# A change to a kernel

A Trainium2 kernel in Tile for eight cores. Each change is traced through the code before it is run; then its result is given, and at the end why.

## The inputs

From the reference program:

~~~python
D_MODEL = 2048
BATCH = 1
SEQ = 256
DEPTH = 1
N_META = 16
CHUNK = 64
MIX_WIDTH = D_MODEL
GLA_WIDTH = MIX_WIDTH // 2
POOL_WIDTH = MIX_WIDTH - GLA_WIDTH
GLA_HEADS = 4
GLA_DV = GLA_WIDTH // GLA_HEADS
GLA_DK = GLA_DV // 2
GLA_KW = GLA_HEADS * GLA_DK
GATE_RANK = 16
GATE_TAU = 16.0
POOL_WINDOWS = (2, 4, 8, 16)
POOL_GROUPS = len(POOL_WINDOWS)
POOL_GC = POOL_WIDTH // POOL_GROUPS
D_FF = 4 * D_MODEL
EPS = 1e-6
SPLIT_POINTS = (
    GLA_KW,
    2 * GLA_KW,
    2 * GLA_KW + GLA_WIDTH,
    2 * GLA_KW + 2 * GLA_WIDTH,
    2 * GLA_KW + 2 * GLA_WIDTH + GATE_RANK,
)
D_IN = 2 * GLA_KW + 2 * GLA_WIDTH + GATE_RANK + POOL_WIDTH
kernel_name = "hybrid_gla_multiscale_pool_meta"
_drawn_inputs = setup_float32
def setup_float32(seed: int = 0) -> dict:
    key = jax.random.key(0)
    ks = jax.random.split(key, 16)
    f32 = jnp.float32
    nrm = lambda k, shape, s: jax.random.normal(k, shape, f32) * s
    return {
        "x": nrm(ks[0], (BATCH, SEQ, D_MODEL), 1.0),
        "meta_tokens": nrm(ks[1], (N_META, D_MODEL), 1.0),
        "norm1_w": 1.0 + nrm(ks[2], (DEPTH, D_MODEL), 0.02),
        "w_in": nrm(ks[3], (DEPTH, D_MODEL, D_IN), D_MODEL ** -0.5),
        "gate_w2": nrm(ks[4], (DEPTH, GATE_RANK, GLA_KW), GATE_RANK ** -0.5),
        "gate_b": nrm(ks[5], (DEPTH, GLA_KW), 0.1),
        "gla_norm_w": 1.0 + nrm(ks[6], (DEPTH, GLA_DV), 0.02),
        "pool_w": nrm(ks[7], (DEPTH, POOL_GROUPS, POOL_GC, POOL_GC), POOL_GC ** -0.5),
        "pool_scale": 1.0 + nrm(ks[8], (DEPTH, POOL_WIDTH), 0.1),
        "w_out": nrm(ks[9], (DEPTH, MIX_WIDTH, D_MODEL), MIX_WIDTH ** -0.5),
        "norm2_w": 1.0 + nrm(ks[10], (DEPTH, D_MODEL), 0.02),
        "mlp_w1": nrm(ks[11], (DEPTH, D_MODEL, D_FF), D_MODEL ** -0.5),
        "mlp_w2": nrm(ks[12], (DEPTH, D_FF, D_MODEL), D_FF ** -0.5),
        "final_norm_w": 1.0 + nrm(ks[13], (D_MODEL,), 0.02),
    }
def setup_float32(seed=0):
    import zlib
    import numpy as np
    out = dict(_drawn_inputs(seed))
    spreads = {}
    factors = {'norm1_w': 3.012,
     'gate_b': 3.486,
     'gla_norm_w': 20.308,
     'norm2_w': 10.806,
     'final_norm_w': 21.343,
     'pool_scale': 3.202}
    for name, (base, spread) in spreads.items():
        noise = np.random.default_rng([zlib.crc32(name.encode()), seed]).standard_normal(out[name].shape)
        drawn = base * np.exp(spread * noise) if base else spread * noise
        out[name] = __import__('jax').numpy.asarray(drawn.astype(out[name].dtype))
    for name, factor in factors.items():
        out[name] = (out[name] * factor).astype(out[name].dtype)
    return out
def setup_inputs():
    return {k: jnp.asarray(v).astype(jnp.bfloat16) for k, v in setup_float32(0).items()}
~~~

## The kernel

This version passes the check below.

~~~python
import math
import ml_dtypes
import numpy as np
from concourse import mybir, bass
F32 = mybir.dt.float32
BF = mybir.dt.bfloat16
I32 = mybir.dt.int32
ALU = mybir.AluOpType
ACTF = mybir.ActivationFunctionType
AX = mybir.AxisListType
GROUPS = [list(range(8))]
EPS = 1e-6
D = 2048
KT = 16
def input_shard_spec():
    ax = ("core_a", "core_b", "hbm")
    head = ("core_a", "core_b")
    return {
        "gate_w2": (None, None, head),
        "gate_b": (None, head),
        "gla_norm_w": (None, "hbm"),
        "pool_w": (None, head, "hbm", None),
        "pool_scale": (None, head),
        "w_out": (None, None, ax),
        "norm2_w": (None, ax),
        "mlp_w1": (None, None, ax),
        "mlp_w2": (None, ax, None),
        "final_norm_w": (ax,),
    }
def _tables():
    ident = np.eye(128, dtype=np.float32)
    causal = (np.arange(128)[:, None] <= np.arange(128)[None, :]).astype(np.float32)
    sel8 = np.zeros((128, 16), np.float32)
    for p in range(128):
        sel8[p, p // 8] = 1.0
    common = np.concatenate([ident, causal, sel8], axis=1)
    per = np.zeros((8, 128, 258), np.float32)
    per16 = np.zeros((8, 16, 128), np.float32)
    for pid in range(8):
        w = (2, 4, 8, 16)[pid // 2]
        cur = np.zeros((128, 128), np.float32)
        prev = np.zeros((128, 128), np.float32)
        for t in range(128):
            for u in range(t - w + 1, t + 1):
                if u >= 0:
                    cur[u, t] += 1.0 / w
                else:
                    prev[128 + u, t] += 1.0 / w
            cur[t, t] -= 1.0
        per[pid, :, 0:128] = cur
        per[pid, :, 128:256] = prev
        per[pid, :, 256 + pid // 4] = 1.0
        per16[pid] = prev[112:128]
    return common.astype(ml_dtypes.bfloat16), per.astype(ml_dtypes.bfloat16), per16.astype(ml_dtypes.bfloat16)
def kernel(tc, ins, outs):
    nc = tc.nc
    x, meta, w_in = ins["x"], ins["meta_tokens"], ins["w_in"]
    out = outs[0]
    common_np, per_np, per16_np = _tables()
    c_tab = nc.inline_tensor(common_np, name="common_table")
    p_tab = nc.inline_tensor(per_np, name="core_table")
    p16_tab = nc.inline_tensor(per16_np, name="meta_table")
    from contextlib import ExitStack
    with ExitStack() as es:
        W = es.enter_context(tc.sbuf_pool(name="w", bufs=1))
        psT = es.enter_context(tc.psum_pool(name="psT", bufs=4))
        psA = es.enter_context(tc.psum_pool(name="psA", bufs=4))
        def sb(shape, dt, name, tag=None):
            return W.tile(shape, dt, name=name, tag=tag or name)
        def ptf(shape, name):
            return psT.tile(shape, F32, name=name, tag="T")
        def pt(shape, dt, name):
            return psT.tile(shape, dt, name=name, tag="T")
        def pa(shape, name):
            return psA.tile(shape, F32, name=name, tag="A")
        NB = 4
        C0 = 192
        NR = [144, 128]
        COL = [0, 144]
        poolG = [sb([128, 8, 256], BF, f"poolG{b}") for b in range(2)]
        glaG = [sb([128, 8, 130], BF, f"glaG{b}") for b in range(2)]
        hG = [sb([128, 8, 258], BF, f"hG{b}") for b in range(2)]
        rG = [[sb([128, 8, 64], BF, f"rG{b}_{j}") for j in range(NB)] for b in range(2)]
        fG = [[sb([128, 8, C0], BF, f"fGa{b}"), sb([128, 8, 260 - C0], BF, f"fGb{b}")] for b in range(2)]
        pP = [sb([128, 16, NR[b]], BF, f"pP{b}") for b in range(2)]
        rA = [sb([128, 8, NR[b]], BF, f"rA{b}") for b in range(2)]
        rB = [sb([128, 8, NR[b]], BF, f"rB{b}") for b in range(2)]
        shared = [t[:] for t in rA + rB + poolG + glaG + hG + rG[0] + rG[1] + fG[0] + fG[1]]
        cc = es.enter_context(tc.collective(replica_groups=GROUPS, shared_outs=shared, sems=22))
        es.enter_context(tc.manual_schedule())
        sems = list(cc.sems)
        def gather(dst, src):
            s = sems.pop()
            inc = cc.remote_dma_broadcast_einops(dst[:].bitcast(I32), src[:].bitcast(I32), remote_sem=s, repeat="R p f -> S p R f")
            cc.wait_inc(s, inc, acquire=[dst[:]])
        def a2a(dst, src):
            s = sems.pop()
            inc = cc.remote_dma_broadcast_einops(dst[:], src, remote_sem=s, rearrange="R p S c -> S p R c")
            cc.wait_inc(s, inc, acquire=[dst[:]])
        AHEAD = 3
        HOLD_AT = 5
        stream = []
        hold = {}
        def paced(out_, in_):
            d = nc.sync.dma_start(out=out_, in_=in_)
            if len(stream) in hold:
                tc.add_manual_dep(d.ins, hold[len(stream)].ins.name,
                                  mybir.DependencyInfo(mybir.DependencyClass.Sync, mybir.DependencyReason.DATA), reason="exchange first")
            if len(stream) >= AHEAD:
                tc.add_manual_dep(d.ins, stream[-AHEAD].ins.name,
                                  mybir.DependencyInfo(mybir.DependencyClass.Sync, mybir.DependencyReason.DATA), reason="pace")
            stream.append(d)
        ctab = sb([128, 272], BF, "ctab")
        xb = [sb([128, D], BF, f"x{b}") for b in range(2)]
        xm = sb([16, D], BF, "xm")
        xm8 = sb([128, 256], BF, "xm8")
        n1r = sb([16, 128], BF, "n1r")
        wg = sb([128, KT, 16], BF, "wg")
        win = sb([128, KT, 512], BF, "win")
        gw2 = sb([16, 128], BF, "gw2")
        gbr = sb([1, 128], BF, "gbr")
        vecs = sb([5, 128], BF, "vecs")
        ptab = sb([128, 258], BF, "ptab")
        tprev16 = sb([16, 128], BF, "ptab16")
        pw = sb([128, 256], BF, "pw")
        wv = w_in[0].rearrange("(k p) c -> p k c", p=128)
        nc.scalar.dma_start(out=ctab[:], in_=c_tab[:, :])
        nc.scalar.dma_start(out=n1r[:], in_=ins["norm1_w"][0, :].rearrange("(k p) -> k p", p=128))
        nc.scalar.dma_start(out=xm8[:], in_=meta[:, :].rearrange("r (c f) -> (r c) f", f=256))
        nc.scalar.preload_act_table_set("natural_log_exp_and_others")
        def load_x(b):
            for hf in range(2):
                nc.sync.dma_start(out=xb[b][:, hf * 1024:hf * 1024 + 1024], in_=x[0, b * 128:b * 128 + 128, hf * 1024:hf * 1024 + 1024])
        load_x(0)
        nc.sync.dma_start(out=xm[:], in_=meta[:, :])
        pid = nc.sync.partition_id()
        col = pid * 512 + (pid + 2) // 8 * 16
        def load_win(k0, k1):
            nc.sync.dma_start(out=win[:, k0:k1, :], in_=wv[:, k0:k1, bass.ds(col, 512)])
        load_win(0, 4)
        nc.sync.dma_start(out=wg[:], in_=wv[:, :, 3072:3088])
        load_win(4, 9)
        nc.sync.dma_start(out=gw2[:], in_=ins["gate_w2"][0, :, :])
        nc.sync.dma_start(out=gbr[:], in_=ins["gate_b"][:, :])
        load_win(9, 14)
        load_win(14, 16)
        nc.sync.dma_start(out=ptab[:], in_=p_tab[bass.ds(pid, 1), :, :].rearrange("a p c -> p (a c)"))
        nc.sync.dma_start(out=tprev16[:], in_=p16_tab[bass.ds(pid, 1), :, :].rearrange("a p c -> p (a c)"))
        nc.sync.dma_start(out=vecs[0:1, :], in_=ins["gla_norm_w"][:, :])
        nc.sync.dma_start(out=vecs[1:3, :], in_=ins["pool_scale"][0, :].rearrange("(a p) -> a p", p=128))
        nc.sync.dma_start(out=vecs[3:5, :], in_=ins["norm2_w"][0, :].rearrange("(a p) -> a p", p=128))
        load_x(1)
        nc.sync.dma_start(out=pw[:], in_=ins["pool_w"][0, 0, :, :])
        wo = sb([128, 16, 256], BF, "wo")
        wov = ins["w_out"][0].rearrange("(k p) c -> p k c", p=128)
        xr = sb([128, 2, 256], BF, "xr")
        fnw = sb([128, 256], BF, "fnw")
        fnws = sb([128, 256], F32, "fnws")
        w1 = [sb([128, KT, 256], BF, f"w1_{i}") for i in range(4)]
        w1v = ins["mlp_w1"][0].rearrange("(k p) c -> p k c", p=128)
        w2 = [sb([128, 2, D], BF, f"w2_{i}") for i in range(2)]
        w2v = ins["mlp_w2"][0].rearrange("(m p) c -> p m c", p=128)
        def load_w2(i, dst):
            for m in range(2):
                for c in range(0, D, 1024):
                    paced(dst[:, m, c:c + 1024], w2v[:, 2 * i + m, c:c + 1024])
        def load_weights():
            paced(xr[:], x[0].rearrange("(b p) c -> p b c", p=128)[:, :, bass.ds(pid * 256, 256)])
            for k in (8, 12, 0, 4):
                paced(wo[:, k:k + 4], wov[:, k:k + 4])
            for i in range(4):
                for k in range(0, KT, 4):
                    paced(w1[i][:, k:k + 4], w1v[:, k:k + 4, i * 256:(i + 1) * 256])
            for i in range(2):
                load_w2(i, w2[i])
        zero = sb([128, 256], BF, "zero")
        nc.vector.memset(zero[:], 0.0)
        def warm(n):
            ps = pt([128, 256], F32, "warm")
            for _ in range(n):
                nc.tensor.matmul(ps[:], zero[:, 0:128], zero[:], start=True, stop=True)
        onesf = sb([128, 128], F32, "onesf")
        nc.gpsimd.memset(onesf[:], 1.0)
        onesb = sb([128, 272], BF, "onesb")
        nc.gpsimd.memset(onesb[:], 1.0)
        epsb = {}
        for n_ in (256, D):
            epsb[n_] = sb([128, 1], F32, f"eps{n_}")
            nc.gpsimd.memset(epsb[n_][:], n_ * EPS)
        sT = [sb([128, 128], BF, f"sT{b}") for b in range(2)]
        for b in range(2):
            nc.gpsimd.memset(sT[b][:], 0.0)
        ident = ctab[:, 0:128]
        identf = sb([128, 128], F32, "identf")
        causal = sb([128, 128], I32, "causal")
        sel8 = sb([128, 16], F32, "sel8")
        nc.gpsimd.tensor_copy(sel8[:], ctab[:, 256:272])
        nc.gpsimd.tensor_copy(identf[:], ident)
        nc.gpsimd.tensor_copy(causal[:], ctab[:, 128:256])
        b80 = sb([128, 1], F32, "b80")
        nc.gpsimd.memset(b80[:], 80.0)
        tcur, tprev = ptab[:, 0:128], ptab[:, 128:256]
        flags = sb([128, 2], F32, "flags")
        mIb = [sb([128, 128], BF, f"mI{i}") for i in range(2)]
        mI = [t[:] for t in mIb]
        def half_selectors():
            nc.gpsimd.tensor_copy(flags[:], ptab[:, 256:258])
            for i in range(2):
                nc.gpsimd.tensor_scalar(out=mI[i], in0=ident, scalar1=flags[:, i:i + 1], scalar2=None, op0=ALU.mult)
        def vec_cols(src, n, name, scale=1.0):
            ps = pt([128, 16], BF, "psvec")
            nc.tensor.transpose(ps[:, 0:n], src[0:n, :], ident[0:n, 0:n])
            t = sb([128, n], F32, name)
            nc.vector.tensor_scalar(out=t[:], in0=ps[:, 0:n], scalar1=scale, scalar2=None, op0=ALU.mult)
            return t
        xT = sb([128, KT, 272], BF, "xT")
        junk = sb([128, D], BF, "junk")
        R = sb([128, 272], F32, "R")
        rm = sb([16, 1], F32, "rm")
        def rsq(dst, src, n):
            nc.scalar.activation(dst, src, ACTF.Ln, bias=epsb[n][0:dst.shape[0], :])
            nc.scalar.activation(dst, dst, ACTF.Exp, scale=-0.5)
        def trans_x(b, half):
            ps = pt([128, 8, 128], BF, "psx")
            for k8 in range(8):
                k = half * 8 + k8
                nc.tensor.transpose(ps[:, k8, :], xb[b][:, k * 128:(k + 1) * 128], ident)
            return ps
        def evac_x(b, half, ps, act=False, q=None):
            c0 = 16 + 128 * b
            if q is not None:
                k0 = 8 * half + 4 * q
                nc.vector.tensor_tensor(out=xT[:, k0:k0 + 4, c0:c0 + 128], in0=ps[:, 4 * q:4 * q + 4],
                                        in1=n1[:, k0:k0 + 4].unsqueeze(2).to_broadcast([128, 4, 128]), op=ALU.mult)
            elif act:
                for k8 in range(8):
                    nc.scalar.activation(xT[:, 8 * half + k8, c0:c0 + 128], ps[:, k8, :], ACTF.Copy, scale=n1[:, 8 * half + k8:8 * half + k8 + 1])
            else:
                nc.vector.tensor_tensor(out=xT[:, 8 * half:8 * half + 8, c0:c0 + 128], in0=ps[:],
                                        in1=n1[:, 8 * half:8 * half + 8].unsqueeze(2).to_broadcast([128, 8, 128]), op=ALU.mult)
        ss = sb([128, 2], F32, "ss")
        rs = sb([128, 2], F32, "rs")
        ssm = sb([128, 1], F32, "ssm")
        rstd = [rs[:, b:b + 1] for b in range(2)]
        def stats(b):
            nc.scalar.activation(junk[:], xb[b][:], ACTF.Square, accum_out=ss[:, b:b + 1])
        def stats_meta():
            nc.scalar.activation(junk[:, 0:256], xm8[:], ACTF.Square, accum_out=ssm[:])
            psz = pt([16, 1], F32, "psz")
            nc.tensor.matmul(psz[:], sel8[:], ssm[:], start=True, stop=True)
            return psz
        def make_R(b):
            ps = pt([128, 144], F32, "psR")
            if b == 0:
                nc.tensor.matmul(ps[:, 0:16], rm[:].to_broadcast([16, 128]), identf[0:16, 0:16], start=True, stop=True)
            nc.tensor.matmul(ps[:, 16:144], rstd[b].to_broadcast([128, 128]), identf[:], start=True, stop=True)
            lo = 16 * b
            nc.vector.tensor_copy(R[:, 16 + 128 * b - 16 + lo:144 + 128 * b], ps[:, lo:144])
        COL = [0, 144]
        def proj_mm(ps, b, blk, k0, k1):
            n, c0 = NR[b], COL[b]
            for k in range(k0, k1):
                nc.tensor.matmul(ps, win[:, k, blk * 128:blk * 128 + 128], xT[:, k, c0:c0 + n], start=(k == 0), stop=(k == KT - 1))
        def send_proj(b, pss):
            n = NR[b]
            pay = pP[b]
            dst = pay[:, 0:8, :].rearrange("p (i d) c -> p i d c", d=2)
            nb = 4 // len(pss)
            for t, ps in enumerate(pss):
                src = ps.unsqueeze(2).to_broadcast([128, nb, 2, n])
                if t % 2 == 0:
                    nc.scalar.copy(dst[:, t * nb:(t + 1) * nb], src)
                else:
                    nc.vector.tensor_copy(dst[:, t * nb:(t + 1) * nb], src)
            a2a(rA[b], pay[:, 0:8, :])
            two = pay[:].rearrange("p (h s two) c -> p h s two c", h=2, two=2)
            last = nc.vector.tensor_copy(two[:, 1, :, 0, :], two[:, 0, :, 0, :])
            a2a(rB[b], pay[:].rearrange("p (s two) c -> p s two c", two=2)[:, :, 0, :])
            return last
        nat_m = sb([16, 256], BF, "nat_m")
        nat = [sb([128, 256], BF, f"nat{b}") for b in range(2)]
        def natural_mm(b, meta_rows=False, pool=None):
            o = 0 if meta_rows else NR[b] - 128
            n = 16 if meta_rows else 128
            ps = (pool or pa)([n, 2, 128], "psn")
            for vi in range(2):
                for i in range(2):
                    nc.tensor.matmul(ps[:, vi, :], rB[b][:, 2 + 4 * vi + i, o:o + n], mI[i], start=(i == 0), stop=(i == 1))
            return ps[:].rearrange("p a c -> p (a c)")
        LNQS = -0.5 * math.log(128.0)
        EQ2 = sb([128, 256], F32, "EQ")
        EK2 = sb([128, 256], F32, "EK")
        EQ = [EQ2[:, 128 * b:128 * b + 128] for b in range(2)]
        EK = [EK2[:, 128 * b:128 * b + 128] for b in range(2)]
        sc = sb([128, 4], F32, "sc")
        bias = sb([128, 4], F32, "bias")
        Em = sb([128, 16], F32, "Em")
        gT = sb([16, 272], BF, "gT")
        glr_m = sb([16, 16], BF, "glr_m")
        glr = sb([128, 2, 16], BF, "glr")
        psgl = {}
        def gate_proj(g):
            n, c0 = (16, 0) if g == 0 else (128, 128 * g - 112)
            psgl[g] = pt([128, 16], F32, "psgl")
            for k in range(KT):
                nc.tensor.matmul(psgl[g][0:n, :], xT[:, k, c0:c0 + n], wg[:, k, :], start=(k == 0), stop=(k == KT - 1))
        def gate_in(b):
            if b == 0:
                nc.vector.tensor_scalar(out=glr_m[:], in0=psgl[0][0:16, :], scalar1=rm[:], scalar2=None, op0=ALU.mult)
            nc.vector.tensor_scalar(out=glr[:, b, :], in0=psgl[1 + b][:], scalar1=rstd[b], scalar2=None, op0=ALU.mult)
            ps = pt([16, 144], BF, "psgT")
            if b == 0:
                nc.tensor.transpose(ps[:, 0:16], glr_m[:], ident[0:16, 0:16])
            nc.tensor.transpose(ps[:, 16:144], glr[:, b, :], ident)
            lo = 16 * b
            nc.vector.tensor_copy(gT[:, COL[b]:COL[b] + NR[b]], ps[:, lo:144])
        ab = sb([128, 272], F32, "ab")
        mn = sb([128, 272], F32, "mn")
        G = sb([128, 272], F32, "G")
        E = sb([128, 2, 256], F32, "E")
        def gates(b):
            cs = slice(COL[b], COL[b] + NR[b])
            pg = pt([128, 144], F32, "pg")[:, 0:NR[b]]
            nc.tensor.matmul(pg, gw2[:], gT[:, cs], start=True, stop=False)
            nc.tensor.matmul(pg, gbr[:], onesb[0:1, 0:NR[b]], start=False, stop=True)
            nc.scalar.activation(ab[:, cs], pg, ACTF.Abs)
            nc.vector.tensor_scalar(out=mn[:, cs], in0=pg, scalar1=0.0, scalar2=None, op0=ALU.min)
            nc.scalar.activation(ab[:, cs], ab[:, cs], ACTF.Exp, scale=-1.0)
            nc.scalar.activation(ab[:, cs], ab[:, cs], ACTF.Ln, bias=1.0)
        def cumulate(b):
            cs = slice(COL[b], COL[b] + NR[b])
            nc.vector.tensor_tensor_scan(out=G[:, cs], data0=mn[:, cs], data1=ab[:, cs],
                                         initial=0.0 if b == 0 else G[:, 143:144], op0=ALU.add, op1=ALU.subtract)
        def decays(b):
            r0, r1, g0 = G[:, 79:80], G[:, 207:208], G[:, 15:16]
            r = (r0, r1)[b]
            nc.gpsimd.tensor_scalar(out=bias[:, 2 * b:2 * b + 1], in0=r, scalar1=1.0 / 16, scalar2=None, op0=ALU.mult)
            nc.gpsimd.tensor_scalar(out=bias[:, 2 * b + 1:2 * b + 2], in0=r, scalar1=-1.0 / 16, scalar2=LNQS, op0=ALU.mult, op1=ALU.add)
            if b == 0:
                nc.gpsimd.tensor_tensor(out=sc[:, 0:1], in0=r0, in1=g0, op=ALU.subtract)
                nc.gpsimd.tensor_scalar(out=Em[:], in0=G[:, 0:16], scalar1=g0, scalar2=None, op0=ALU.subtract)
            else:
                nc.gpsimd.tensor_tensor(out=sc[:, 1:2], in0=r1, in1=r0, op=ALU.subtract)
                nc.gpsimd.tensor_tensor(out=sc[:, 2:3], in0=r1, in1=g0, op=ALU.subtract)
        def expo(b):
            rows = slice(16 + 128 * b, 144 + 128 * b)
            es = slice(128 * b, 128 * b + 128)
            nc.scalar.activation(E[:, 1, es], G[:, rows], ACTF.Exp, scale=-1.0 / 16, bias=bias[:, 2 * b:2 * b + 1])
            nc.scalar.activation(E[:, 0, es], G[:, rows], ACTF.Exp, scale=1.0 / 16, bias=bias[:, 2 * b + 1:2 * b + 2])
            if b == 0:
                nc.scalar.activation(Em[:], Em[:], ACTF.Exp, scale=-1.0 / 16)
                nc.scalar.activation(sc[:, 0:1], sc[:, 0:1], ACTF.Exp, scale=1.0 / 16)
            else:
                nc.scalar.activation(sc[:, 1:3], sc[:, 1:3], ACTF.Exp, scale=1.0 / 16)
            nc.vector.tensor_tensor(out=EK[b], in0=E[:, 1, es], in1=R[:, rows], op=ALU.mult)
            nc.vector.tensor_tensor(out=EQ[b], in0=E[:, 0, es], in1=R[:, rows], op=ALU.mult)
            if b == 0:
                nc.gpsimd.tensor_tensor(out=Em[:], in0=Em[:], in1=R[:, 0:16], op=ALU.mult)
        ppay = [sb([128, 256], BF, f"ppay{b}") for b in range(2)]
        cv = [sb([128, 128], BF, f"cv{b}") for b in range(2)]
        def pool_conv(b):
            ps = pt([128, 128], F32, "psc")
            if b == 0:
                nc.tensor.matmul(ps[:], nat_m[:, 128:256], tprev16, start=True, stop=False)
            else:
                nc.tensor.matmul(ps[:], nat[0][:, 128:256], tprev, start=True, stop=False)
            nc.tensor.matmul(ps[:], nat[b][:, 128:256], tcur, start=False, stop=True)
            nc.vector.tensor_copy(cv[b][:], ps[:])
        def pool_mm(b):
            ps2 = [pa([128, 128], "psp") for _ in range(2)]
            for dh in range(2):
                nc.tensor.matmul(ps2[dh][:], pw[:, dh * 128:(dh + 1) * 128], cv[b][:], start=True, stop=True)
            return ps2
        gpay = [sb([128, 130], BF, f"gpay{b}") for b in range(2)]
        S0 = sb([128, 128], F32, "S0")
        ki = [sb([128, 128], BF, f"ki{b}") for b in range(2)]
        qd = [sb([128, 128], BF, f"qd{b}") for b in range(2)]
        Sb = [sb([128, 128], BF, f"Sb{b}") for b in range(2)]
        ke = sb([128, 16], BF, "ke")
        keT = sb([16, 128], BF, "keT")
        kn = sb([128, 128], BF, "kn")
        rr = [sb([128, 128], F32, f"rr{b}") for b in range(2)]
        er = [sb([128, 128], F32, f"er{b}") for b in range(2)]
        o2 = [sb([128, 128], BF, f"o2{b}") for b in range(2)]
        def keys(b):
            o = NR[b] - 128
            nc.vector.tensor_tensor(out=ki[b][:], in0=rA[b][:, 1, o:o + 128], in1=EK[b], op=ALU.mult)
            nc.vector.tensor_tensor(out=qd[b][:], in0=rA[b][:, 0, o:o + 128], in1=EQ[b], op=ALU.mult)
            if b == 0:
                nc.vector.tensor_tensor(out=ke[:], in0=rA[0][:, 1, 0:16], in1=Em[:], op=ALU.mult)
        def scores(b):
            pss = pt([128, 128], F32, "pss")
            nc.tensor.matmul(pss[:], ki[b][:], qd[b][:], start=True, stop=True)
            nc.vector.copy_predicated(sT[b][:], causal[:], pss[:])
        def meta_keys():
            ps = pt([16, 128], BF, "pske")
            nc.tensor.transpose(ps[:], ke[:], ident)
            nc.vector.tensor_copy(keT[:], ps[:])
        def meta_state():
            ps0 = pt([128, 128], F32, "ps0")
            nc.tensor.matmul(ps0[:], keT[:], nat_m[:, 0:128], start=True, stop=True)
            nc.vector.tensor_scalar(out=Sb[0][:], in0=ps0[:], scalar1=sc[:, 0:1], scalar2=None, op0=ALU.mult)
            return ps0
        def gla_o(b):
            pso = pa([128, 128], "pso")
            nc.tensor.matmul(pso[:], nat[b][:, 0:128], sT[b][:], start=True, stop=False)
            nc.tensor.matmul(pso[:], Sb[b][:], qd[b][:], start=False, stop=True)
            return pso
        def next_state(ps0):
            pskn = pt([128, 128], BF, "pskn")
            nc.tensor.transpose(pskn[:], ki[0][:], ident)
            nc.vector.tensor_copy(kn[:], pskn[:])
            nc.vector.tensor_scalar(out=S0[:], in0=ps0[:], scalar1=sc[:, 2:3], scalar2=None, op0=ALU.mult)
            psd = pt([128, 128], F32, "psd")
            nc.tensor.matmul(psd[:], kn[:], nat[0][:, 0:128], start=True, stop=True)
            nc.vector.scalar_tensor_tensor(out=Sb[1][:], in0=psd[:], scalar=sc[:, 1:2], in1=S0[:], op0=ALU.mult, op1=ALU.add)
        def r_mm(b, pool=None):
            o = NR[b] - 128
            psr = (pool or pa)([128, 128], "psr")
            for i in range(2):
                nc.tensor.matmul(psr[:], mI[i], rB[b][:, 4 + i, o:o + 128], start=(i == 0), stop=(i == 1))
            return psr
        def mix(b, fill):
            psr = r_mm(b, None if b == 0 else ptf)
            psm_ = natural_mm(0, True) if b == 0 else None
            psn = natural_mm(b, pool=None if b == 0 else ptf)
            nc.vector.tensor_tensor(out=rr[b][:], in0=psr[:], in1=R[:, 16 + 128 * b:144 + 128 * b], op=ALU.mult)
            nc.scalar.activation(nat[b][:], psn, ACTF.Copy, scale=rstd[b])
            nc.scalar.activation(er[b][:], rr[b][:], ACTF.Relu, bias=b80[:])
            nc.scalar.activation(er[b][:], er[b][:], ACTF.Exp, scale=-1.0, bias=b80[:])
            nc.scalar.activation(er[b][:], er[b][:], ACTF.Ln, bias=1.0)
            nc.scalar.activation(er[b][:], er[b][:], ACTF.Exp, scale=-1.0)
            if b == 0:
                nc.vector.tensor_scalar(out=nat_m[:], in0=psm_, scalar1=rm[:], scalar2=None, op0=ALU.mult)
            fill(0)
            ps0 = meta_state() if b == 0 else None
            pool_conv(b)
            pso = gla_o(b)
            fill(1)
            ps2 = pool_mm(b)
            nc.vector.tensor_scalar(out=ppay[b][:, 0:128], in0=ps2[0][:], scalar1=vc[:, 1:2], scalar2=None, op0=ALU.mult)
            nc.scalar.activation(ppay[b][:, 128:256], ps2[1][:], ACTF.Copy, scale=vc[:, 2:3])
            gather(poolG[b], ppay[b])
            nc.scalar.activation(o2[b][:], pso[:], ACTF.Square)
            nc.vector.scalar_tensor_tensor(out=rr[b][:], in0=rr[b][:], scalar=glaw[:], in1=er[b][:], op0=ALU.mult, op1=ALU.mult)
            fill(2)
            pq = pt([128, 1], F32, "pq")
            nc.tensor.matmul(pq[:], o2[b][:], onesb[:, 0:1], start=True, stop=True)
            nc.vector.tensor_tensor(out=gpay[b][:, 0:128], in0=pso[:], in1=rr[b][:], op=ALU.mult)
            last = nc.vector.tensor_copy(gpay[b][:, 128:130].bitcast(F32), pq[:])
            gather(glaG[b], gpay[b])
            return ps0, last
        hres = [sb([128, 256], F32, f"hres{b}") for b in range(2)]
        hpay = [sb([128, 258], BF, f"hpay{b}") for b in range(2)]
        ysb = sb([128, 2, 4, 256], BF, "ysum")
        hb = [sb([128, 256], BF, f"hb{b}") for b in range(2)]
        jk = [sb([128, 256], BF, f"jk{b}") for b in range(2)]
        ha = [sb([128, 256], F32, f"ha{b}") for b in range(2)]
        rh = [sb([128, 4], F32, f"rh{b}") for b in range(2)]
        def pool_sum(b):
            pv = poolG[b][:].rearrange("p (g j) c -> p g j c", j=2)
            for g2 in range(2):
                gs = slice(2 * g2, 2 * g2 + 2)
                nc.vector.tensor_tensor(out=ysb[:, b, gs], in0=pv[:, gs, 0, :], in1=pv[:, gs, 1, :], op=ALU.add)
        def wout_pool(b):
            psp = pt([128, 256], F32, "psp2")
            for i in range(8):
                g, dh = i // 2, i % 2
                nc.tensor.matmul(psp[:], ysb[:, b, g, dh * 128:(dh + 1) * 128], wo[:, 8 + i, :], start=(i == 0), stop=(i == 7))
            nc.vector.tensor_tensor(out=hres[b][:], in0=psp[:], in1=xr[:, b, :], op=ALU.add)
        def head_rstd(b):
            ssg = glaG[b][:, :, 128:130].bitcast(F32).rearrange("p (h j) c -> p h (j c)", j=2)
            nc.vector.tensor_tensor(out=rh[b][:], in0=ssg[:, :, 0], in1=ssg[:, :, 1], op=ALU.add)
            rsq(rh[b][:], rh[b][:], 256)
        def wout_gla(b):
            h = hres[b]
            ph = []
            for hd in range(4):
                ph.append((pa if hd < 2 or b == 0 else ptf)([128, 256], "ph"))
                for j in range(2):
                    r = hd * 2 + j
                    nc.tensor.matmul(ph[hd][:], glaG[b][:, r, 0:128], wo[:, r, :], start=(j == 0), stop=(j == 1))
            nc.scalar.activation(ha[b][:], ph[1][:], ACTF.Copy, scale=rh[b][:, 1:2])
            nc.vector.scalar_tensor_tensor(out=h[:], in0=ph[0][:], scalar=rh[b][:, 0:1], in1=h[:], op0=ALU.mult, op1=ALU.add)
            nc.vector.scalar_tensor_tensor(out=ha[b][:], in0=ph[2][:], scalar=rh[b][:, 2:3], in1=ha[b][:], op0=ALU.mult, op1=ALU.add)
            nc.vector.scalar_tensor_tensor(out=h[:], in0=ph[3][:], scalar=rh[b][:, 3:4], in1=h[:], op0=ALU.mult, op1=ALU.add)
            nc.vector.tensor_tensor(out=hb[b][:], in0=h[:], in1=ha[b][:], op=ALU.add)
        def send_h(b):
            h = hres[b]
            ps = [pt([128, 128], BF, "pth") for _ in range(2)]
            for ct in range(2):
                nc.tensor.transpose(ps[ct][:], hb[b][:, ct * 128:(ct + 1) * 128], ident)
            nc.vector.tensor_scalar(out=hpay[b][:, 0:128], in0=ps[0][:], scalar1=vc[:, 3:4], scalar2=None, op0=ALU.mult)
            nc.vector.tensor_scalar(out=hpay[b][:, 128:256], in0=ps[1][:], scalar1=vc[:, 4:5], scalar2=None, op0=ALU.mult)
            gather(hG[b], hpay[b])
            nc.vector.tensor_tensor(out=h[:], in0=h[:], in1=ha[b][:], op=ALU.add)
        aTb = sb([128, 2, 8, 128], BF, "aT")
        aT = [aTb[:, b] for b in range(2)]
        r2 = [sb([128, 1], F32, f"r2_{b}") for b in range(2)]
        def mlp_scale(b):
            if True:
                nc.vector.tensor_reduce(out=r2[b][:], in_=hG[b][:, :, 256:258].bitcast(F32).rearrange("p r c -> p (r c)"), axis=AX.X, op=ALU.add)
                nc.vector.tensor_scalar(out=r2[b][:], in0=r2[b][:], scalar1=1.0 / D, scalar2=EPS, op0=ALU.mult, op1=ALU.add)
                nc.vector.reciprocal(r2[b][:], r2[b][:])
        def mlp1(b, mps, pool=None):
            for mp in mps:
                ps = (pool or pa)([128, 2, 128], "psu")
                for m2 in range(2):
                    for k in range(KT):
                        r, ct = k // 2, k % 2
                        nc.tensor.matmul(ps[:, m2, :], w1[mp][:, k, m2 * 128:(m2 + 1) * 128],
                                         hG[b][:, r, ct * 128:(ct + 1) * 128], start=(k == 0), stop=(k == KT - 1))
                up = sb([128, 2, 128], BF, f"up{b}_{mp}", tag=f"up{mp % 2}")
                nc.scalar.activation(up[:], ps[:], ACTF.Relu)
                nc.vector.tensor_tensor(out=aT[b][:, 2 * mp:2 * mp + 2, :], in0=up[:], in1=ps[:], op=ALU.mult)
        def w2r(m, j):
            return w2[m // 2][:, m % 2, :].rearrange("p (s j c) -> p s j c", s=8, j=NB)[:, :, j, :]
        def send_y(b, j, ps):
            pay = sb([128, 8, 64], BF, f"mp{b}_{j}")
            if j % 2 == 0:
                nc.scalar.activation(pay[:], ps[:], ACTF.Copy, scale=r2[b][:])
            else:
                nc.vector.tensor_scalar(out=pay[:], in0=ps[:], scalar1=r2[b][:], scalar2=None, op0=ALU.mult)
            a2a(rG[b][j], pay[:])
        pm = []
        def mlp2_stream(b, m0, m1):
            if m0 == 0:
                pm.extend(pa([128, 8, 64], "psm2") for _ in range(NB))
            for m in range(m0, m1):
                for j in range(NB):
                    nc.tensor.matmul(pm[j][:], aT[b][:, m, :], w2r(m, j), start=(m == 0), stop=(m == 7))
        def mlp2_piece(b, j):
            ps = pt([128, 8, 64], F32, "psm3")
            for m in range(8):
                nc.tensor.matmul(ps[:], aT[b][:, m, :], w2r(m, j), start=(m == 0), stop=(m == 7))
            send_y(b, j, ps)
        y = [sb([128, 256], F32, f"y{b}") for b in range(2)]
        fpay = [[sb([128, C0], BF, f"fpa{b}"), sb([128, 260 - C0], BF, f"fpb{b}")] for b in range(2)]
        psy = {}
        ysum0 = sb([128, 256], F32, "ysum0")
        def sum_piece(b, j):
            if b == 0:
                nc.vector.tensor_reduce(out=ysum0[:, j * 64:(j + 1) * 64], in_=rG[b][j][:].rearrange("p r c -> p c r"), axis=AX.X, op=ALU.add)
                psy[0] = ysum0
                return
            if j == 0:
                psy[b] = pa([128, 256], "psy")
            for r in range(8):
                nc.tensor.matmul(psy[b][:, j * 64:(j + 1) * 64], ident, rG[b][j][:, r, :], start=(r == 0), stop=(r == 7))
        def send_f(b, part):
            c0, c1 = (0, C0) if part == 0 else (C0, 256)
            n = c1 - c0
            jk = sb([128, n], BF, f"jf{b}_{part}")
            nc.vector.tensor_tensor(out=y[b][:, c0:c1], in0=psy[b][:, c0:c1], in1=hres[b][:, c0:c1], op=ALU.add)
            nc.scalar.activation(jk[:], y[b][:, c0:c1], ACTF.Square,
                                 accum_out=fpay[b][1][:, 256 - C0 + 2 * part:256 - C0 + 2 * part + 2].bitcast(F32))
            nc.vector.tensor_tensor(out=fpay[b][part][:, 0:n], in0=y[b][:, c0:c1], in1=fnws[:, c0:c1], op=ALU.mult)
            gather(fG[b][part], fpay[b][part])
        def final(b):
            r3 = sb([128, 1], F32, f"r3_{b}")
            nc.vector.tensor_reduce(out=r3[:], in_=fG[b][1][:, :, 256 - C0:260 - C0].bitcast(F32), axis=AX.XY, op=ALU.add)
            rsq(r3[:], r3[:], D)
            ot = sb([128, 8, 256], BF, f"ot{b}", tag=f"x{b}")
            for half in range(2):
                r0, r1 = half * 4, half * 4 + 4
                nc.vector.tensor_scalar(out=ot[:, r0:r1, 0:C0], in0=fG[b][0][:, r0:r1, :], scalar1=r3[:], scalar2=None, op0=ALU.mult)
                nc.scalar.activation(ot[:, r0:r1, C0:256], fG[b][1][:, r0:r1, 0:256 - C0], ACTF.Copy, scale=r3[:])
                nc.sync.dma_start(out=out[0, b * 128:(b + 1) * 128, half * 1024:(half + 1) * 1024].rearrange("p (r c) -> p r c", c=256), in_=ot[:, r0:r1, :])
        warm(11)
        t0 = trans_x(0, 0)
        n1 = vec_cols(n1r, 16, "n1", D ** 0.5)
        t1 = trans_x(0, 1)
        psm = pt([128, KT, 16], BF, "psm")
        for k in range(KT):
            nc.tensor.transpose(psm[:, k, :], xm[:, k * 128:(k + 1) * 128], ident[0:16, 0:16])
        evac_x(0, 0, t0)
        nc.vector.tensor_tensor(out=xT[:, :, 0:16], in0=psm[:], in1=n1[:].unsqueeze(2).to_broadcast([128, KT, 16]), op=ALU.mult)
        evac_x(0, 1, t1)
        stats(0)
        psz = stats_meta()
        rsq(rm[:], psz[:], D)
        rsq(rs[:, 0:1], ss[:, 0:1], D)
        pp0 = [pa([128, 1, 144], "pst")[:] for _ in range(4)]
        def proj0(k0, k1):
            for k in range(k0, k1):
                for blk in range(4):
                    proj_mm(pp0[blk][:, 0], 0, blk, k, k + 1)
        def proj1(blk, k0=0, k1=KT):
            proj_mm(pp1[blk // 2][:, blk % 2], 1, blk, k0, k1)
        warm(2)
        proj0(0, 4)
        gate_proj(0)
        gate_proj(1)
        warm(3)
        gate_in(0)
        make_R(0)
        gates(0)
        cumulate(0)
        proj0(4, 9)
        decays(0)
        proj0(9, 16)
        expo(0)
        half_selectors()
        vc = vec_cols(vecs, 5, "vc")
        glaw = sb([128, 1], F32, "glaw")
        nc.vector.tensor_scalar(out=glaw[:], in0=vc[:, 0:1], scalar1=16.0, scalar2=None, op0=ALU.mult)
        hold[0] = send_proj(0, pp0)
        t2 = trans_x(1, 0)
        t3 = trans_x(1, 1)
        evac_x(1, 0, t2, act=True)
        evac_x(1, 1, t3, q=0)
        pp1 = [pt([128, 2, 128], F32, "pst")[:] for _ in range(2)]
        keys(0)
        evac_x(1, 1, t3, q=1)
        proj1(0, 0, 8)
        scores(0)
        meta_keys()
        def fill0(i):
            (lambda: proj1(0, 8, 16), lambda: proj1(1, 0, 8), lambda: proj1(1, 8, 16))[i]()
        ps0, last = mix(0, fill0)
        hold[HOLD_AT] = last
        load_weights()
        proj1(2)
        proj1(3)
        stats(1)
        rsq(rs[:, 1:2], ss[:, 1:2], D)
        gate_proj(2)
        gate_in(1)
        make_R(1)
        gates(1)
        send_proj(1, pp1)
        cumulate(1)
        decays(1)
        w2b = sb([128, 4, D], BF, "w2b", tag="win")
        for i in range(2):
            w2.append(w2b[:, 2 * i:2 * i + 2])
            load_w2(2 + i, w2[2 + i])
        paced(fnw[:], ins["final_norm_w"][:].partition_broadcast(128))
        warm(4)
        pool_sum(0)
        wout_pool(0)
        head_rstd(0)
        expo(1)
        wout_gla(0)
        nc.scalar.activation(jk[0][:], hb[0][:], ACTF.Square, accum_out=hpay[0][:, 256:258].bitcast(F32))
        next_state(ps0)
        warm(3)
        send_h(0)
        keys(1)
        scores(1)
        mix(1, lambda i: warm(2))
        warm(4)
        mlp_scale(0)
        mlp1(0, [0])
        pool_sum(1)
        mlp1(0, [1])
        wout_pool(1)
        head_rstd(1)
        wout_gla(1)
        nc.scalar.activation(jk[1][:], hb[1][:], ACTF.Square, accum_out=hpay[1][:, 256:258].bitcast(F32))
        mlp1(0, [2])
        send_h(1)
        mlp1(0, [3])
        mlp2_stream(0, 0, 2)
        mlp_scale(1)
        mlp1(1, [0, 1, 2, 3], ptf)
        nc.vector.tensor_scalar(out=fnws[:], in0=fnw[:], scalar1=D ** 0.5, scalar2=None, op0=ALU.mult)
        mlp2_stream(0, 2, 8)
        for j in range(NB):
            send_y(0, j, pm[j])
        mlp2_piece(1, 0)
        for j in range(4):
            sum_piece(0, j)
        send_f(0, 0)
        send_f(0, 1)
        mlp2_piece(1, 1)
        sum_piece(1, 0)
        final(0)
        mlp2_piece(1, 2)
        sum_piece(1, 1)
        mlp2_piece(1, 3)
        sum_piece(1, 2)
        send_f(1, 0)
        sum_piece(1, 3)
        send_f(1, 1)
        final(1)
~~~

## The check

Each version is built for the chip and then run in the instruction-level simulator with its race detector on. The run must end, and the outputs must be finite and agree with the reference within bounds. A version can fail by a data race, a semaphore race, a deadlock, NaN or inf, wrong values, a read of memory that it has not written, or a refusal by the build. The simulator fills memory that was never written with NaN and refuses most reads of bytes that still belong to an earlier tile. Tile gives a tile its slot at its first write; tiles of one tag take their slots in the order in which the code first writes them, while other ready work may be reordered; a deadlock over slots is found when the kernel is built. The race detector takes semaphore waits and drains, with what follows from them, as order. Queue order serves between TensorE's matmuls and transposes, except in the row-tile case below; on another engine it does not order a compute instruction's write after an earlier compute instruction's read, whatever the distance. It also counts as data races, when nothing orders them, two engines on one PSUM bank and 32-partition quadrant, reads included; two matmuls from different row tiles of one tiling mode into one bank and quadrant; and two Pool instructions in which different Q7 cores both read or both write the same 16 partitions, the cores being counted from each operand's start partition. A wait on an engine's compute instruction covers its earlier compute instructions. Most reads of SBUF or PSUM bytes last written under another tensor's name are refused, padding included.

## Change 1, to the kernel above

~~~diff
--- before.py
+++ after.py
@@ -125,14 +125,12 @@
         pw = sb([128, 256], BF, "pw")
         wv = w_in[0].rearrange("(k p) c -> p k c", p=128)
         nc.scalar.dma_start(out=ctab[:], in_=c_tab[:, :])
-        nc.scalar.dma_start(out=n1r[:], in_=ins["norm1_w"][0, :].rearrange("(k p) -> k p", p=128))
-        nc.scalar.dma_start(out=xm8[:], in_=meta[:, :].rearrange("r (c f) -> (r c) f", f=256))
+        nc.sync.dma_start(out=xb[0][:, 0:1024], in_=x[0, 0:128, 0:1024])
+        nc.scalar.dma_start(out=xb[0][:, 1024:2048], in_=x[0, 0:128, 1024:2048])
         nc.scalar.preload_act_table_set("natural_log_exp_and_others")
-        def load_x(b):
-            for hf in range(2):
-                nc.sync.dma_start(out=xb[b][:, hf * 1024:hf * 1024 + 1024], in_=x[0, b * 128:b * 128 + 128, hf * 1024:hf * 1024 + 1024])
-        load_x(0)
-        nc.sync.dma_start(out=xm[:], in_=meta[:, :])
+        nc.gpsimd.dma_start(out=n1r[:], in_=ins["norm1_w"][0, :].rearrange("(k p) -> k p", p=128))
+        nc.gpsimd.dma_start(out=xm[:], in_=meta[:, :])
+        nc.gpsimd.dma_start(out=xm8[:], in_=meta[:, :].rearrange("r (c f) -> (r c) f", f=256))
         pid = nc.sync.partition_id()
         col = pid * 512 + (pid + 2) // 8 * 16
         def load_win(k0, k1):
@@ -149,7 +147,8 @@
         nc.sync.dma_start(out=vecs[0:1, :], in_=ins["gla_norm_w"][:, :])
         nc.sync.dma_start(out=vecs[1:3, :], in_=ins["pool_scale"][0, :].rearrange("(a p) -> a p", p=128))
         nc.sync.dma_start(out=vecs[3:5, :], in_=ins["norm2_w"][0, :].rearrange("(a p) -> a p", p=128))
-        load_x(1)
+        for hf in range(2):
+            nc.sync.dma_start(out=xb[1][:, hf * 1024:hf * 1024 + 1024], in_=x[0, 128:256, hf * 1024:hf * 1024 + 1024])
         nc.sync.dma_start(out=pw[:], in_=ins["pool_w"][0, 0, :, :])
         wo = sb([128, 16, 256], BF, "wo")
         wov = ins["w_out"][0].rearrange("(k p) c -> p k c", p=128)
@@ -242,8 +241,13 @@
         rs = sb([128, 2], F32, "rs")
         ssm = sb([128, 1], F32, "ssm")
         rstd = [rs[:, b:b + 1] for b in range(2)]
+        ssh = sb([128, 2], F32, "ssh")
         def stats(b):
-            nc.scalar.activation(junk[:], xb[b][:], ACTF.Square, accum_out=ss[:, b:b + 1])
+            if b == 0:
+                nc.scalar.activation(junk[:], xb[b][:], ACTF.Square, accum_out=ss[:, b:b + 1])
+            else:
+                for hf in range(2):
+                    nc.scalar.activation(junk[:, hf * 1024:hf * 1024 + 1024], xb[b][:, hf * 1024:hf * 1024 + 1024], ACTF.Square, accum_out=ssh[:, hf:hf + 1])
         def stats_meta():
             nc.scalar.activation(junk[:, 0:256], xm8[:], ACTF.Square, accum_out=ssm[:])
             psz = pt([16, 1], F32, "psz")
@@ -397,7 +401,7 @@
             nc.tensor.transpose(ps[:], ke[:], ident)
             nc.vector.tensor_copy(keT[:], ps[:])
         def meta_state():
-            ps0 = pt([128, 128], F32, "ps0")
+            ps0 = pa([128, 128], "ps0")
             nc.tensor.matmul(ps0[:], keT[:], nat_m[:, 0:128], start=True, stop=True)
             nc.vector.tensor_scalar(out=Sb[0][:], in0=ps0[:], scalar1=sc[:, 0:1], scalar2=None, op0=ALU.mult)
             return ps0
@@ -406,11 +410,11 @@
             nc.tensor.matmul(pso[:], nat[b][:, 0:128], sT[b][:], start=True, stop=False)
             nc.tensor.matmul(pso[:], Sb[b][:], qd[b][:], start=False, stop=True)
             return pso
-        def next_state(ps0):
+        def next_state():
             pskn = pt([128, 128], BF, "pskn")
             nc.tensor.transpose(pskn[:], ki[0][:], ident)
             nc.vector.tensor_copy(kn[:], pskn[:])
-            nc.vector.tensor_scalar(out=S0[:], in0=ps0[:], scalar1=sc[:, 2:3], scalar2=None, op0=ALU.mult)
+            nc.gpsimd.tensor_scalar(out=S0[:], in0=S0[:], scalar1=sc[:, 2:3], scalar2=None, op0=ALU.mult)
             psd = pt([128, 128], F32, "psd")
             nc.tensor.matmul(psd[:], kn[:], nat[0][:, 0:128], start=True, stop=True)
             nc.vector.scalar_tensor_tensor(out=Sb[1][:], in0=psd[:], scalar=sc[:, 1:2], in1=S0[:], op0=ALU.mult, op1=ALU.add)
@@ -420,10 +424,10 @@
             for i in range(2):
                 nc.tensor.matmul(psr[:], mI[i], rB[b][:, 4 + i, o:o + 128], start=(i == 0), stop=(i == 1))
             return psr
-        def mix(b, fill):
+        def mix(b, fill, mid=lambda: None):
             psr = r_mm(b, None if b == 0 else ptf)
+            psn = natural_mm(b, pool=None if b == 0 else ptf)
             psm_ = natural_mm(0, True) if b == 0 else None
-            psn = natural_mm(b, pool=None if b == 0 else ptf)
             nc.vector.tensor_tensor(out=rr[b][:], in0=psr[:], in1=R[:, 16 + 128 * b:144 + 128 * b], op=ALU.mult)
             nc.scalar.activation(nat[b][:], psn, ACTF.Copy, scale=rstd[b])
             nc.scalar.activation(er[b][:], rr[b][:], ACTF.Relu, bias=b80[:])
@@ -437,11 +441,14 @@
             pool_conv(b)
             pso = gla_o(b)
             fill(1)
+            mid()
             ps2 = pool_mm(b)
             nc.vector.tensor_scalar(out=ppay[b][:, 0:128], in0=ps2[0][:], scalar1=vc[:, 1:2], scalar2=None, op0=ALU.mult)
             nc.scalar.activation(ppay[b][:, 128:256], ps2[1][:], ACTF.Copy, scale=vc[:, 2:3])
             gather(poolG[b], ppay[b])
             nc.scalar.activation(o2[b][:], pso[:], ACTF.Square)
+            if b == 0:
+                nc.scalar.copy(S0[:], ps0[:])
             nc.vector.scalar_tensor_tensor(out=rr[b][:], in0=rr[b][:], scalar=glaw[:], in1=er[b][:], op0=ALU.mult, op1=ALU.mult)
             fill(2)
             pq = pt([128, 1], F32, "pq")
@@ -449,7 +456,7 @@
             nc.vector.tensor_tensor(out=gpay[b][:, 0:128], in0=pso[:], in1=rr[b][:], op=ALU.mult)
             last = nc.vector.tensor_copy(gpay[b][:, 128:130].bitcast(F32), pq[:])
             gather(glaG[b], gpay[b])
-            return ps0, last
+            return last
         hres = [sb([128, 256], F32, f"hres{b}") for b in range(2)]
         hpay = [sb([128, 258], BF, f"hpay{b}") for b in range(2)]
         ysb = sb([128, 2, 4, 256], BF, "ysum")
@@ -577,8 +584,6 @@
         nc.vector.tensor_tensor(out=xT[:, :, 0:16], in0=psm[:], in1=n1[:].unsqueeze(2).to_broadcast([128, KT, 16]), op=ALU.mult)
         evac_x(0, 1, t1)
         stats(0)
-        psz = stats_meta()
-        rsq(rm[:], psz[:], D)
         rsq(rs[:, 0:1], ss[:, 0:1], D)
         pp0 = [pa([128, 1, 144], "pst")[:] for _ in range(4)]
         def proj0(k0, k1):
@@ -589,63 +594,75 @@
             proj_mm(pp1[blk // 2][:, blk % 2], 1, blk, k0, k1)
         warm(2)
         proj0(0, 4)
+        psz = stats_meta()
+        rsq(rm[:], psz[:], D)
         gate_proj(0)
         gate_proj(1)
-        warm(3)
         gate_in(0)
+        proj0(4, 5)
         make_R(0)
         gates(0)
         cumulate(0)
-        proj0(4, 9)
+        proj0(5, 9)
         decays(0)
         proj0(9, 16)
         expo(0)
         half_selectors()
-        vc = vec_cols(vecs, 5, "vc")
-        glaw = sb([128, 1], F32, "glaw")
-        nc.vector.tensor_scalar(out=glaw[:], in0=vc[:, 0:1], scalar1=16.0, scalar2=None, op0=ALU.mult)
         hold[0] = send_proj(0, pp0)
         t2 = trans_x(1, 0)
         t3 = trans_x(1, 1)
-        evac_x(1, 0, t2, act=True)
+        stats(1)
+        evac_x(1, 0, t2)
+        pp1 = [pt([128, 2, 128], F32, "pst")[:] for _ in range(2)]
+        warm(3)
+        keys(0)
         evac_x(1, 1, t3, q=0)
-        pp1 = [pt([128, 2, 128], F32, "pst")[:] for _ in range(2)]
-        keys(0)
-        evac_x(1, 1, t3, q=1)
         proj1(0, 0, 8)
         scores(0)
         meta_keys()
+        vc = vec_cols(vecs, 5, "vc")
         def fill0(i):
-            (lambda: proj1(0, 8, 16), lambda: proj1(1, 0, 8), lambda: proj1(1, 8, 16))[i]()
-        ps0, last = mix(0, fill0)
+            if i == 0:
+                proj1(2, 0, 8)
+            elif i == 1:
+                proj1(0, 8, 12)
+                proj1(2, 8, 12)
+            else:
+                proj1(0, 12, 16)
+        def mid0():
+            evac_x(1, 1, t3, q=1)
+        glaw = sb([128, 1], F32, "glaw")
+        nc.vector.tensor_scalar(out=glaw[:], in0=vc[:, 0:1], scalar1=16.0, scalar2=None, op0=ALU.mult)
+        last = mix(0, fill0, mid0)
         hold[HOLD_AT] = last
         load_weights()
-        proj1(2)
-        proj1(3)
-        stats(1)
+        nc.vector.tensor_tensor(out=ss[:, 1:2], in0=ssh[:, 0:1], in1=ssh[:, 1:2], op=ALU.add)
         rsq(rs[:, 1:2], ss[:, 1:2], D)
         gate_proj(2)
+        proj1(1, 0, 8)
         gate_in(1)
+        proj1(1, 8, 16)
         make_R(1)
         gates(1)
-        send_proj(1, pp1)
+        proj1(2, 12, 16)
+        proj1(3)
         cumulate(1)
         decays(1)
+        send_proj(1, pp1)
+        expo(1)
         w2b = sb([128, 4, D], BF, "w2b", tag="win")
         for i in range(2):
             w2.append(w2b[:, 2 * i:2 * i + 2])
             load_w2(2 + i, w2[2 + i])
         paced(fnw[:], ins["final_norm_w"][:].partition_broadcast(128))
-        warm(4)
+        warm(2)
         pool_sum(0)
         wout_pool(0)
         head_rstd(0)
-        expo(1)
         wout_gla(0)
         nc.scalar.activation(jk[0][:], hb[0][:], ACTF.Square, accum_out=hpay[0][:, 256:258].bitcast(F32))
-        next_state(ps0)
-        warm(3)
         send_h(0)
+        next_state()
         keys(1)
         scores(1)
         mix(1, lambda i: warm(2))
~~~

### Trace

1. Hunks in diff order.
 - Loads: x block 0 is split over sync and scalar; `n1r`, `xm` and `xm8` move to gpsimd.
 - `load_x(1)` is written out inline.
 - `stats(1)` becomes two half-width squares with sums in new `ssh` [128,2].
 - `ps0` moves from tag T to tag A.
 - `next_state` scales `S0` in place on gpsimd.
 - `mix` swaps `natural_mm` calls, gains `mid`, copies `ps0` to `S0` on ACT, and returns only `last`.
 - The main sequence moves `stats_meta`, `vc`, `glaw`, `stats(1)`, `evac_x(1,1,t3,q=1)`, the `proj1` pieces, `send_proj(1)`, `expo(1)` and `next_state`, and changes the warm calls.

2. Loads. `xb[0]` columns 0:1024 and 1024:2048 cover all 2048 columns, rows 0:128. `xb[1]` takes rows 128:256 in both halves. `n1r`, `xm` and `xm8` keep their patterns, and no load casts or transposes. The Trainium skill's DMA page allows plain DMAs from GpSimd; the moved ones are plain. Readers `vec_cols(n1r…)`, the `xm` transposes and the `xm8` square all come later in the code, so Tile gives them waits.

3. Half sums. `stats(1)` writes `ssh[:,0:1]` and `ssh[:,1:2]`, both before `tensor_tensor(out=ss[:, 1:2], in0=ssh[:, 0:1], in1=ssh[:, 1:2])`. The halves cover columns 0..2047 once. `rsq(rs[:,1:2], …)` follows that add. `ss[:,0:1]` still comes from the full-width branch. `junk` is overwritten by ACT repeatedly, with Tile tracking it. Values agree up to rounding.

4. Meta statistics. Does anything read `rm` before its new writer? Its first readers are `gate_in(0)` (`glr_m`) and `make_R(0)`; `rsq(rm[:], psz[:], D)` precedes both. `proj0(0,4)` touches only `win`, `xT` and `pp0`. T tiles there are psz, two psgl, psgT, psR and pg in sequence. By psgT at most psz and two psgl are held, and psz is freed by ACT without needing PE. That closes.

5. Do the split projections destroy a partial sum? Per the Trainium skill's PSUM page, a first_mm matmul clears the written bits over the whole bank in its quadrants. `pp1[0]` holds blk 0 and 1; `pp1[1]` holds blk 2 and 3.
 - Bank of `pp1[0]`: `proj1(0,0,8)`, `proj1(0,8,12)`, `proj1(0,12,16)`, and only then `proj1(1,0,8)` with start at k=0, and `proj1(1,8,16)`. Blk 0 is finished when the bits are cleared.
 - Bank of `pp1[1]`: `proj1(2,0,8)`, `(2,8,12)`, `(2,12,16)`, then `proj1(3)` in full. Blk 2 is finished first.
 Interleaving occurs only between banks. Every blk gets k=0..15 once. The order of issue closes the question.

6. Is `xT` present for each piece? `evac_x(1,0,t2)` gives k 0..7, before `proj1(0,0,8)` and `proj1(2,0,8)`. q=0 gives k0=8, so k 8..11, issued before `mix(0)`; `fill(1)` reads 8..11. q=1 gives k0=12, so k 12..15, in `mid()` after `fill(1)`; `fill(2)` reads 12..15. `gate_proj(2)`, reading all k, comes after mix. The writer always precedes the reader.

7. T slots, four, in order of first write from t2: t2, t3, warm, `pp1[0]` (proj1(0,0,8)), pss, pske, psvec, `pp1[1]` (fill 0), psc, pq. t3 is held until `mid`. At pss: t2 is freed by the first evac, and warm has no reader beyond PE. At `pp1[1]`: t3 and `pp1[0]` are held, plus a psvec soon freed by DVE. At psc: t3, `pp1[0]`, `pp1[1]` and psc make four. pq follows the `cv` copy and q=1 evac on DVE, neither waiting for pq. The copy of psc waits for matmuls using `nat_m`/`nat[0]`, whose producers do not need a T slot. No cycle.

8. A slots in `mix(0)`: psr, psn, psm_ and ps0 fill four. pso needs one back: psr is read by the first DVE op, which has no dependence on pso. `ps2[0]` and `ps2[1]` need psn (ACT copy to `nat[0]`) and psm_ (`nat_m`), both issued earlier. Held then: ps0, pso, ps2[0], ps2[1], exactly four. ps0 is freed by `nc.scalar.copy(S0[:], ps0[:])`, pso by the `gpay` multiply. `wout_gla(0)` takes four A tiles later, when all those readers have been issued, and none needs a ph tile. At ps0's first write `pp0` must be gone; `send_proj(0)` read all four. This closes.

9. Do ACT and DVE collide on ps0's bank? DVE reads it for `Sb[0]`, ACT for `S0`. Both touch one tile, and Tile serializes same-bank pairs of different engines within a tensor. t2/t3 are read by DVE only.

10. `S0`: ACT writes it in `mix(0)`; gpsimd scales it with `sc[:,2:3]`; DVE reads it into `Sb[1]`. `sc[:,2:3]` is written by `decays(1)` on gpsimd, then exponentiated in `expo(1)`, now earlier, before `next_state()`. Pool operands are all SBUF, so PSUM access is not an issue. Each Pool core reads and writes its own partitions. Result is ps0·sc, as before. `Sb[1]` is ready before `mix(1)`, whose `gla_o(1)` reads it.

11. `expo(1)` needs G columns 144..271 (`cumulate(1)`), bias columns 2:4 (`decays(1)`), and R columns 144..271 (`make_R(1)`): all earlier. It writes separate halves of E, EK2 and EQ2, which `keys(0)` does not read. `gates(1)` reads `gT` from `gate_in(1)`, whose `rstd[1]` is ready.

12. Names: `vc` is assigned before `glaw`, and both before `mix(0)`; `half_selectors` comes before. The `mix` result is a single value, `last`, and `hold[5]` takes it. `next_state()` has no argument. `mix(1, …)` uses the default `mid`. Nothing uses outer `ps0` any more.

13. Slot "win": `w2b` is first written after `proj1(3)`, the last reader of `win`. The paced DMAs then wait for PE, which waits on no paced load up to that point. `hold[0]` and `hold[5]` name instructions issued before `load_weights()`. Does moving `send_proj(1)` behind `cumulate`/`decays` create a wait across cores? Its data come from `proj1` only, and semaphore pop order is unchanged: projection 0, poolG0, glaG0, projection 1.

14. Block 1 T slots: `pp1[0]`, `pp1[1]`, then psgl, psgT, psR, pg. psgl is freed by the `glr` multiply, which needs `rstd[1]` from ACT, before psgT's transpose. Later `send_h` takes two pth and `next_state` pskn and psd; psp2 is already read, so four suffice, and `keys(1)`/pss follow freed ones.

15. Weighing. No fault was found. The riskiest changes are the split accumulation of blk 0 and 2 in shared banks, closed by `proj1(1, 0, 8)` and `proj1(3)` coming after the last pieces, and ps0 in the fully used A pool, closed by the ACT copy to `S0` before `wout_gla(0)`. How the exchange shares the gpsimd queue with the moved loads is not printed. The forecast is a pass.

Verdict before the run: it passes the check (chance of passing: 90 in 100).

### Result

The version passed the check.

## Why change 1 passed

A near version deadlocked:

~~~text
concourse.bass_interp.DeadlockException: Deadlock detected!
Tile psc_563 (needed by I-564, InstMatmult from kernel.py::368) is waiting for a slot of tag 'T' of pool 'psT' (bufs=4); all of that tag's slots are held by ps0_560, pst_502, pst_503, psx_490.
If the tiles on a line above must be live at the same time, raise bufs= for their tag or give some of them another tag.
Core 0, ins I-565, InstMatmult from kernel.py::371 deadlocked waiting for instruction I-564, InstMatmult from kernel.py::368 to start in instruction I-565
Core 0, ins I-566, InstTensorCopy from kernel.py::372 deadlocked waiting for instruction I-565, InstMatmult from kernel.py::371 to complete in instruction I-566
[cut]
~~~

From that version to this one (the hunks that bear on the fault; 3 others are left out):

~~~diff
--- before.py
+++ after.py
@@ -402,5 +402,5 @@
             nc.vector.tensor_copy(keT[:], ps[:])
         def meta_state():
-            ps0 = pt([128, 128], F32, "ps0")
+            ps0 = pa([128, 128], "ps0")
             nc.tensor.matmul(ps0[:], keT[:], nat_m[:, 0:128], start=True, stop=True)
             nc.vector.tensor_scalar(out=Sb[0][:], in0=ps0[:], scalar1=sc[:, 0:1], scalar2=None, op0=ALU.mult)
@@ -411,9 +411,9 @@
             nc.tensor.matmul(pso[:], Sb[b][:], qd[b][:], start=False, stop=True)
             return pso
-        def next_state(ps0):
+        def next_state():
             pskn = pt([128, 128], BF, "pskn")
             nc.tensor.transpose(pskn[:], ki[0][:], ident)
             nc.vector.tensor_copy(kn[:], pskn[:])
-            nc.vector.tensor_scalar(out=S0[:], in0=ps0[:], scalar1=sc[:, 2:3], scalar2=None, op0=ALU.mult)
+            nc.gpsimd.tensor_scalar(out=S0[:], in0=S0[:], scalar1=sc[:, 2:3], scalar2=None, op0=ALU.mult)
             psd = pt([128, 128], F32, "psd")
             nc.tensor.matmul(psd[:], kn[:], nat[0][:, 0:128], start=True, stop=True)
@@ -448,4 +448,6 @@
             gather(poolG[b], ppay[b])
             nc.scalar.activation(o2[b][:], pso[:], ACTF.Square)
+            if b == 0:
+                nc.scalar.copy(S0[:], ps0[:])
             nc.vector.scalar_tensor_tensor(out=rr[b][:], in0=rr[b][:], scalar=glaw[:], in1=er[b][:], op0=ALU.mult, op1=ALU.mult)
             fill(2)
~~~

The tightest place is tag T (four banks) inside `mix(0)`. `evac_x(1, 1, t3, q=1)` now runs in `mid()`, so t3 stays live across `pool_conv(0)`. Both `pp1` tiles are also live, because `fill(0)` has first-written the second one and `send_proj(1)` reads them much later. That is three slots, and `psc` takes the fourth.

It fits only because `ps0 = pa([128, 128], "ps0")` puts the state tile under tag A. In the near version ps0 was a T tile that lived until `next_state(ps0)`. The message lists exactly `ps0_560, pst_502, pst_503, psx_490` as holders when `psc_563` needs a slot. psx_490 is t3 by the code, since t2 was fully evacuated. Its release sits on VectorE behind the `cv` copy, I-566, which waits for the psc matmuls I-565 and I-564. The other three are released later still, so nothing can move.

In tag A, psr, psn and psm_ free their slots through readers issued before they are reused. `nc.scalar.copy(S0[:], ps0[:])` ends ps0's life inside `mix(0)`, and `next_state` scales the SBUF copy instead.

The rule is from the message: a first write waits until one of its tag's four slots is released. The build found the near fault, so no program reached a chip.

The trace in hindsight. The forecast was right. Step 7 decided it: at psc it counts t3, `pp1[0]`, `pp1[1]` and psc as four, and sees that pq comes after the q=1 evacuation. A T-tagged ps0 would be a fifth, which is the near version's deadlock. Step 8 closes the other half, with ps0, pso and two ps2 tiles as exactly four A slots. The result settles step 15's doubt about gpsimd loads beside the exchange for the simulator only. The separate effect of the `S0` copy, with ps0 in tag A but read late, was not run.

To carry over. When an evacuation is deferred past code that opens new PSUM tiles, count the live tiles of that tag at each first write up to the deferred read, including long-lived tiles whose last reader comes much later in the code.
